# A change to a kernel

A Trainium2 kernel in raw Bass. Each change is traced through the code before it is run; then its result is given, and at the end why.

## The inputs

From the reference program:

~~~python
D_MODEL = 1024
BATCH = 1
SEQ = 256
DEPTH = 2
CHUNK = 64
GLA_HEADS = 4
GLA_DK = 64
GLA_DV = 128
GLA_RANK = 16
GLA_TAU = 16.0
RET_HEADS = 4
RET_DK = 128
RET_DV = 128
ROPE_BASE = 10000.0
D_FF = 2816
N_EXPERTS = 8
TOP_K = 2
D_FF_EXPERT = 1408
EPS = 1e-6
GLA_QK = GLA_HEADS * GLA_DK
GLA_V = GLA_HEADS * GLA_DV
RET_QK = RET_HEADS * RET_DK
RET_V = RET_HEADS * RET_DV
MIX_WIDTH = GLA_V + RET_V
IN_SPLITS = (GLA_QK, GLA_QK, GLA_V, GLA_V, GLA_RANK, RET_QK, RET_QK, RET_V, RET_V)
IN_WIDTH = sum(IN_SPLITS)
N_DENSE = (DEPTH + 1) // 2
N_MOE = DEPTH // 2
F32 = jnp.float32
CTX_LEN = 256
GRID_W = 64
MLA_HEADS = 8
QK_NOPE_DIM = 64
QK_ROPE_DIM = 32
QK_HEAD_DIM = QK_NOPE_DIM + QK_ROPE_DIM
V_HEAD_DIM = 64
Q_LORA_RANK = 256
KV_LORA_RANK = 128
MLA_OUT = MLA_HEADS * V_HEAD_DIM
CONV_DIM = 512
CONV_K = 3
D_IN = Q_LORA_RANK + KV_LORA_RANK + QK_ROPE_DIM + 3 * CONV_DIM
KV_COL_START = Q_LORA_RANK
KV_COL_END = Q_LORA_RANK + KV_LORA_RANK + QK_ROPE_DIM
N_MOD = 9
def setup_inputs(seed=0):
    out = dict(first_inputs(seed))
    for name, value in second_inputs(seed + 1).items():
        if name != "x":
            out[name + "_2"] = value
    return out
def setup_inputs(seed=0):
    import zlib
    import numpy as np
    out = dict(_drawn_inputs(seed))
    spreads = {}
    factors = {'norm_mix_g': 3.209,
     'norm_ffn_g': 2.944,
     'gla_b_alpha': 4.683,
     'gla_norm_g': 8.0,
     'ret_gn_g': 4.386,
     'ret_gn_b': 4.281,
     'ctx_2': 3.833,
     'b_ada_2': 3.21,
     'q_norm_w_2': 8.0,
     'kv_norm_w_2': 8.0}
    for name, (base, spread) in spreads.items():
        noise = np.random.default_rng([zlib.crc32(name.encode()), seed]).standard_normal(out[name].shape)
        drawn = base * np.exp(spread * noise) if base else spread * noise
        out[name] = __import__('jax').numpy.asarray(drawn.astype(out[name].dtype))
    for name, factor in factors.items():
        out[name] = (out[name] * factor).astype(out[name].dtype)
    return out
~~~

## The kernel

This version passes the check below. Parts that the changes do not touch are left out, as marked.

~~~python
import math
from contextlib import ExitStack
import numpy as np
import concourse.bass as bass
from concourse import mybir
F32 = mybir.dt.float32
F32R = mybir.dt.float32r
I32 = mybir.dt.int32
U32 = mybir.dt.uint32
ALU = mybir.AluOpType
ACT = mybir.ActivationFunctionType
AX = mybir.AxisListType
P = 128
D = 1024
KT = D // P
SEQ = 256
# ... lines 17 to 28 left out
D_FF = 2816
EXPERTS = 8
# ... lines 31 to 39 left out
ATTN_SCALE = 1.0 / math.sqrt(QK)
MOE = "ffn1.1"
MOE_BLOCKS = (2 * SEQ - EXPERTS) // P + EXPERTS
# ... lines 43 to 47 left out
MASK, GAP, BLOCKED, DIAGONAL, SLOTS, GATES = 1, 2, 3, 4, 5, 6
# ... lines 49 to 110 left out
def program(nc, a, out):
    ctx = ExitStack()
    with ctx:
# ... lines 114 to 117 left out
        def at(name, words, shape, dt=F32, where=None):
            if where is None:
                where = used[0]
                used[0] += -(-words // 8) * 8
                assert used[0] <= arena_words, (name, used[0], arena_words)
            return nc.alloc_sbuf_tensor_at(name, shape, dt, offset=arena_start + 4 * where), where
        X, _ = at("residual", 4096, [P, KT, 512])
        RING, ring_at = at("ring", 2048, [P, 4, 512])
        HN, hn_at = at("hn_split", 8192, [P, 8192], F32R)
        G, g_at = at("hidden_split", 2 * GT * 512, [P, 2 * GT * 512], F32R)
        RAW, _ = at("weights_raw", 3 * 2816, [P, 3, 2816])
        WS, ws_at = at("weights_split", 6 * FFN_GROUP, [P, 3, 2, FFN_GROUP], F32R)
        AH, ah_at = at("ada_halves", 3 * 1024, [P, 2, 4, 3 * P])
        AROW, _ = at("ada_rows", 384, [P, 3 * P])
        TAB, _ = at("tables", TABLE_W, [P, TABLE_W])
        MX, mx_at = at("mix_extra", 2048, [P, 2048])
        COLS, _ = at("vector_columns", PACKS * P, [P, PACKS * P])
        MOD1, _ = at("mod_first", 96, [P, 96])
        MOD2, _ = at("mod_second", 288, [P, 144, 2])
        COND1, _ = at("cond_first", 8, [P, KT])
        COND2, _ = at("cond_second", 16, [P, KT, 2])
        TRIG, trig_at = at("trig", 512, [P, 2, SEQ])
        CONDP1, _ = at("cond_first_padded", KT * 32, [P, KT, 32], F32, g_at + 2 * GT * 512 - 256)
        CONDP2, _ = at("cond_second_padded", KT * 32, [P, KT, 32], F32, trig_at)
        RS, _ = at("rstd", 512, [P, 512])
        AB, _ = at("norm_scale", 16, [P, KT, 2])
        HG, _ = at("half_gate", 16, [P, KT, 2])
        WAL, _ = at("w_alpha", 512, [16, DEPTH, 256])
        ROUT, _ = at("router_w", 64, [P, KT, EXPERTS])
        SMALL, _ = at("small", 96, [P, 96])
        IDX, _ = at("expert_index", 16, [P, 2, EXPERTS], U32)
        BLOCK_EXPERT, _ = at("block_expert", 16, [P, MOE_BLOCKS], I32)
        BLOCKS, _ = at("block_tables", 2 * MOE_BLOCKS, [P, 2 * MOE_BLOCKS])
        PACK, _ = at("vector_rows", 512, [P, PACKS, P], F32, mx_at)
        AF = [at(f"ada_first{i}", KT * D, [P, KT, D], F32, w)[0] for i, w in enumerate((hn_at, g_at))]
        TOKX, _ = at("token_rows", 2048, [P, 2, D], F32, g_at + KT * D)
        TOKC, _ = at("context_rows", 2048, [P, 2, D], F32, g_at + 4096)
        ROWF = [at(f"first_rows{i}", 512, [P, 512], F32, w)[0] for i, w in enumerate((trig_at, mx_at + 1280))]
        POSI, _ = at("positions", 256, [1, SEQ], I32, mx_at + 512)
        POSF, _ = at("positions_float", 256, [1, SEQ], F32, mx_at + 768)
        ANG, _ = at("angles", 768, [P, 3, SEQ], F32, mx_at + 1024)
        QT, _ = at("gla_q", 512, [P, 2, SEQ], F32, g_at)
        KG, _ = at("gla_k", 512, [P, 2, SEQ], F32, g_at + 512)
        VG, _ = at("gla_v", 1024, [P, 2, 512], F32, g_at + 1024)
        RG_G, _ = at("gla_gate", 1024, [P, 4, SEQ], F32, g_at + 2048)
        RQ, _ = at("ret_q", 1024, [P, 4, SEQ], F32, g_at + 3072)
        RK, _ = at("ret_k", 1024, [P, 4, SEQ], F32, g_at + 4096)
        RV, _ = at("ret_v", 1024, [P, 2, 512], F32, g_at + 5120)
        RG_R, _ = at("ret_gate", 1024, [P, 4, SEQ], F32, g_at + 6144)
        GA, _ = at("gla_rank", 256, [16, SEQ], F32, g_at + 7168)
        GD, _ = at("gla_decay", 3584, [P, 7, 512], F32, g_at + 7424)
        QF, _ = at("gla_products", 2048, [P, 4, 512], F32, hn_at + 2048)
        KD, _ = at("gla_key_decayed", 1024, [P, 2, 512], F32, hn_at + 6144)
        SG, _ = at("gla_state", 768, [P, 3, 2, P], F32, hn_at + 7168)
        SC, _ = at("gla_scores", 1024, [P, 8, P], F32, mx_at)
        KR, _ = at("ret_key_rows", 1024, [P, 2, 4, P], F32, mx_at + 1024)
        QD, _ = at("ret_q_decayed", 1024, [P, 4, SEQ], F32, g_at)
        SR, _ = at("ret_scores", 1024, [P, 2, 4, P], F32, g_at + 6144)
        OG, _ = at("gla_out", 1024, [P, 4, SEQ], F32, g_at + 8448)
        OR, _ = at("ret_out", 1024, [P, 4, SEQ], F32, g_at + 9472)
        SR2 = [at(f"ret_state{i}", 512, [P, 4, P], F32, g_at + w)[0] for i, w in enumerate((2048, 2560, 10496))]
        MIXG, _ = at("gla_split", 2048, [P, 2, 4, SEQ], F32R, g_at)
        MIXR, _ = at("ret_split", 2048, [P, 2, 4, SEQ], F32R, g_at + 3072)
        SQO, _ = at("out_squares", 1024, [P, 1024], F32, ring_at)
        RTO, _ = at("out_rstd", 1024, [P, 8, P], F32, ring_at + 1024)
        HROW, _ = at("token_rows_split", 4096, [P, 2, 2, D], F32R, hn_at)
        XB = [at(f"block_split{i}", 2048, [P, 2, KT, P], F32R, hn_at + 4096 + 2048 * i)[0] for i in range(2)]
        W2R, _ = at("expert_down", W2_PAIRS * 2 * D, [P, W2_PAIRS, 2, D], F32, g_at)
        HID, _ = at("block_hidden", FFN_GROUP, [P, FFN_GROUP], F32, g_at + W2_PAIRS * 2 * D)
        HIDT, _ = at("block_hidden_turned", FFN_GROUP, [P, GT, P], F32, g_at + W2_PAIRS * 2 * D + FFN_GROUP)
        RTAB, _ = at("route_tables", 2 * P, [P, 2 * P], F32, trig_at + 256)
        YS, _ = at("block_out_split", 2048, [P, 2, D], F32R, mx_at)
# ... lines 190 to 196 stand in the diff
        UP = [at(f"conv_in{i}", 516, [P, 2, 258], F32, ah_at + 1544 * i + 1024)[0] for i in range(2)]
        CQ, _ = at("latents", 1536, [P, 3, 512], F32, g_at + 6160)
        CNQ, _ = at("q_latent_split", 2048, [P, 2, 2, 512], F32R, ring_at)
        CNK, _ = at("kv_latent_split", 1024, [P, 2, 512], F32R, g_at + 10240)
        KPE, _ = at("rope_key", 512, [QK, 512], F32, mx_at)
        CY, _ = at("conv_out", 1024, [P, 2, 512], F32, mx_at + 512)
        CV = [CY[:, 0, :], CY[:, 1, :], GC[0][:, :], GC[1][:, :]]
        RS2, _ = at("rstd_kv", 512, [P, 512], F32, mx_at + 1536)
        QH, _ = at("mla_q", 4096, [QK, 8, 512], F32, g_at)
        KH, _ = at("mla_k", 4096, [QK, 8, 512], F32, g_at + 4096)
        VH, _ = at("mla_v", 2048, [P, 4, 512], F32, g_at + 8192)
        PR, _ = at("mla_probs", 2048, [P, 4, 512], F32, ring_at)
        PT = [at(f"mla_probs_t{i}", 1024, [P, 2, 4, P], F32, w)[0] for i, w in enumerate((mx_at + 512, g_at + 10240))]
        DG, _ = at("mla_sum_diagonals", 512, [P, 4, P], F32, mx_at)
        XT, _ = at("final_rows", 2048, [P, 2, D], F32, g_at)
        XF, _ = at("final_columns", 2048, [P, KT, SEQ], F32, g_at + 2048)
        PS = [ctx.enter_context(nc.psum_tensor(f"bank{i}", [P, 512], F32)) for i in range(8)]
# ... lines 214 to 233 left out
        x_updated = sem("x_updated")
# ... lines 235 to 275 left out
        S = stage
# ... lines 277 to 348 left out
        def ffn_weights(name):
            i = int(name[-1])
            if name == "ffn1.0":
                gate, upw, dn = a["ffn_w1"][0], a["ffn_w3"][0], a["ffn_w2"][0]
            else:
                x = "1" if name.startswith("ffna") else "2"
                both = a[f"w_ffn{x}_in_2"][i]
                gate, upw, dn = both[:, 0:D_FF], both[:, D_FF:2 * D_FF], a[f"w_ffn{x}_out_2"][i]
# ... lines 357 to 458 left out
        def square_tile(m, T):
            return RS[:, 0:T] if m == 0 else RING[:, 2 + m % 2, 512 - T:512]
# ... lines 461 to 467 stand in the diff
        def h_tile(k):
            return RING[:, k % 4, k // 4 * 256:k // 4 * 256 + 256]
        def up_raw(n):
            return RAW[:, (MOE_B + n // 2) % 3, n % 2 * FFN_GROUP:(n % 2 + 1) * FFN_GROUP]
        def up_split(n, part):
            return WS[:, (MOE_U + n) % 3, part, :]
# ... lines 474 to 477 left out
        def _(sp):
# ... lines 479 to 483 left out
            def load_block(n):
# ... lines 485 to 488 left out
                half = kts // 2
                if half:
                    sp.dma_start(dst[:, 0:half, :], src[:, 0:half, :]).then_inc(raw_full[n % 3], 16)
                    sp.dma_start(dst[:, half:, :], src[:, half:, :]).then_inc(raw_full[n % 3], 16)
# ... lines 493 to 498 left out
            def load_ffn(name):
                turns = FFN[name][0]
                u0, n0 = PH[name]
                gate, up, down = ffn_weights(name)
                with sp.Fori(0, turns) as g:
                    for p in range(15):
# ... lines 505 to 507 left out
                        if p < GT:
                            sp.dma_start(dst[:, 0:KT, 0:P], gate[g][:, :, p * P:(p + 1) * P]).then_inc(raw_full[s], 16)
# ... lines 510 to 514 left out
            def load_experts():
# ... lines 516 to 530 left out
                sp.wait_ge(S["moe_routed"], BLOCKED)
# ... lines 532 to 550 left out
                sp.wait_ge(split_both, MOE_U + UP_UNITS * MOE_BLOCKS)
# ... lines 552 to 578 left out
        def _(pe):
# ... lines 580 to 638 left out
            def norm(stage, T):
# ... lines 640 to 642 left out
                pick = lambda t: tab("tokpick")[:, 7 - t:7 - t + tiles]
# ... lines 644 to 655 left out
            def unit_pair(u, slot, banks, x_parts, wait_k):
# ... lines 657 to 669 left out
            def ffn(name):
# ... lines 671 to 677 left out
                with pe.Fori(0, turns) as g:
                    for p in range(30):
# ... lines 680 to 689 left out
                        else:
                            m = p - 2 * GT
                            pe.wait_ge(x_updated, g * (8 * seg) + (xu + seg * (m - 1)))
# ... lines 693 to 710 left out
            def experts():
                x, x0 = ADA[MOE], XU[MOE]
# ... lines 713 to 715 left out
                        pe.wait_ge(ada_copied, x.chunks + n)
                    ada_half_rows(7, CONDP2, h)
                def ada_turned(n):
# ... lines 719 to 738 stand in the diff
                            if b:
                                pe.wait_ge(S["moe_y_split"], 2 * b)
                            else:
                                pe.wait_ge(S["moe_routed"], SLOTS)
                        pe.wait_ge(split_both, MOE_U + n + 1)
                        for c, (c0, cn) in enumerate(UP_CHUNKS):
                            ps = PS[3 * w + c][:, 0:cn]
                            xh, xl = (XB[b % 2][:, part, k, :] for part in (0, 1))
                            wh, wl = (up_split(n, part)[:, c0:c0 + cn] for part in (0, 1))
                            mm(ps, xh, wh, start=k == 0, stop=False)
                            mm(ps, xl, wh, start=False, stop=False)
                            i = mm(ps, xh, wl, start=False, stop=k == KT - 1)
                            if c == 2:
                                i.then_inc(unit_done, 1)
                            elif v == UP_UNITS - 1:
# ... lines 754 to 761 stand in the diff
                            if v == 11:
                                ada_turned(b + 1)
                def turn(b):
                    for c, (c0, cn) in enumerate(UP_CHUNKS):
# ... lines 766 to 773 stand in the diff
                            i = pe.transpose(PS[7 if c == 1 else 6][:, f * P:(f + 1) * P], HID[:, c0 + f * P:c0 + (f + 1) * P],
                                             tab("ident"))
# ... lines 776 to 791 stand in the diff
                    for f in range(GT):
                        pe.wait_ge(S["moe_hidden_copied"], 3 * b + f // 4 + 1)
                        m = DOWN_PAIRS * b + f // 2
                        pe.wait_ge(wide_full[m % W2_PAIRS], 16 * (m // W2_PAIRS + 2))
                        for h in range(2):
                            i = mm(PS[4 + h][:, :], HIDT[:, f, :], W2R[:, m % W2_PAIRS, f % 2, h * 512:(h + 1) * 512],
                                   start=f == 0, stop=f == GT - 1)
                            if h:
# ... lines 800 to 814 stand in the diff
                    for t in range(2):
                        h = h_tile(k)[:, t * P:(t + 1) * P]
# ... lines 817 to 827 left out
                pe.wait_ge(S["moe_routed"], MASK)
                mm(PS[5][:, 0:8], tab("ones"), mask(0), start=True, stop=False)
                mm(PS[5][:, 0:8], tab("ones"), mask(1), start=False, stop=True)
                mm(PS[5][:, 8:16], BEFORE, mask(0), start=True, stop=True)
                mm(PS[5][:, 16:24], tab("ones"), mask(0), start=True, stop=False)
# ... lines 833 to 847 stand in the diff
                part = lambda k, p: (MIXG, MIXR)[k // 4][:, p, k % 4, :]
                def products(m, k):
                    w = [split_view((u0 + m) % 3, p, KT, P)[:, k, :] for p in (0, 1)]
                    i = passes(PS[m % 2][:, 0:SEQ], w, [part(k, p) for p in (0, 1)], k == order[0], k == order[-1])
# ... lines 852 to 858 left out
                for m in range(2, KT):
                    pe.wait_ge(x_updated, XU[name] + m - 1)
# ... lines 861 to 863 left out
            def out_phase(name, T):
                u0, _ = PH[name]
                seg = T // 256
                for m in range(KT):
                    pe.wait_ge(x_updated, XU[name] + seg * (m - 1))
# ... lines 869 to 1183 left out
        def _(act):
# ... lines 1185 to 1189 left out
            def split(u, slot, raw, full, used):
# ... lines 1191 to 1195 left out
                act.activation(split_view(slot, 0, kts, n), raw, ACT.Copy).then_inc(split_high, 1)
# ... lines 1197 to 1204 left out
            def ahead_loop(g, name, p):
                u0, n0 = PH[name]
                b, half = p // 2, p % 2
# ... lines 1208 to 1212 left out
            def square(m, T, updated, seg=slice(None)):
                act.wait_ge(x_updated, updated)
# ... lines 1215 to 1227 left out
            def norm_high(T, scale, shift):
                for k in range(KT):
                    scaled_[0] += 1
                    act.wait_ge(scaled, scaled_[0])
                    for h in range(T // 256):
# ... lines 1233 to 1235 left out
                        x = act.activation(RING[:, k % 4, c], RING[:, k % 4, c], ACT.Identity, bias=shift(k, h),
                                           scale=scale(k, h))
# ... lines 1238 to 1244 left out
            def ffn(name):
# ... lines 1246 to 1252 left out
                with act.Fori(0, turns) as g:
                    for p in range(30):
# ... lines 1255 to 1266 left out
                        elif p < 2 * GT:
                            act.wait_ge(drained[1], g * GT + (dr[1] + f + 1))
                            act.activation(gs(0, T)[:, f, :], RING[:, 1, 0:T], ACT.Copy).then_inc(g_high, 1)
# ... lines 1270 to 1278 left out
            def ada_parts(g, x, p):
# ... lines 1280 to 1284 left out
                for c in range(x.per):
                    if p == x.use_at[2 * c + 1] + 1:
                        act.wait_ge(ada_used, x.halves(g, c, 1) + 2)
                        act.wait_ge(ada_done, x.done(g, c - 1))
                        act.activation(AROW[:, :], PS[7 - c % 2][:, 0:ADA_COLS], ACT.Copy).then_inc(ada_copied, 1)
            def experts():
                x, x0 = ADA[MOE], XU[MOE]
# ... lines 1292 to 1295 left out
                def copy_ada(n):
                    act.wait_ge(ada_used, x.halves(n, 0, 1) + 2)
                    act.wait_ge(ada_done, x.done(n, -1))
                    act.activation(AROW[:, :], PS[7][:, 0:ADA_COLS], ACT.Copy).then_inc(ada_copied, 1)
                    if n + 1 < x.n_turns:
                        load_ada(n + 1)
                def split_up(n):
                    block = MOE_B + n // 2
# ... lines 1304 to 1314 stand in the diff
                for k in range(KT):
                    scaled_[0] += 1
                    act.wait_ge(scaled, scaled_[0])
                    act.activation(h_tile(k), h_tile(k), ACT.Identity, bias=mod1(1, 3, k), scale=ab(k, 0))\
                        .then_inc(S["route_h"], 1)
                for half in range(2):
                    act.wait_ge(S["h_turned"], half + 1)
                    for t in range(2):
                        act.activation(HROW[:, 0, t, 512 * half:512 * half + 512], PS[2 * t + half][:, :], ACT.Copy)\
                            .then_inc(S["h_row_high"], 1)
                copy_ada(0)
# ... lines 1326 to 1334 stand in the diff
                            copy_ada(b + 1)
                        split_up(UP_UNITS * b + v)
# ... lines 1337 to 1339 left out
                    for c, (c0, cn) in enumerate(UP_CHUNKS):
                        act.wait_ge(S["moe_hidden_turned"], 3 * b + c + 1)
                        act.activation(HIDT[:, 4 * c:4 * c + cn // P, :].rearrange("p a b -> p (a b)"),
# ... lines 1343 to 1361 stand in the diff
                    square(m, SEQ, x0 + KT * (MOE_BLOCKS - 1) + m + 1)
                table(ACT.Sqrt)
                last_square(MOE, x0 + KT * MOE_BLOCKS)
# ... lines 1365 to 1379 left out
            for layer in range(DEPTH):
# ... lines 1381 to 1389 left out
                if layer == 0:
                    for n in range(4):
# ... lines 1392 to 1394 left out
                        act.activation(ROWF[n % 2][:, :], PS[(7, 0)[n % 2]][:, :], ACT.Copy).then_inc(first_copied, 1)
# ... lines 1396 to 1407 left out
                def decay_exp():
                    act.wait_ge(S["decay_made"], layer + 1)
                    for dst, src, s in ((0, 3, 1.0), (1, 3, -1.0), (2, 5, 1.0)):
                        act.activation(GD[:, dst, :], GD[:, src, :], ACT.Exp, scale=s / TAU).then_inc(S["decay_exp"], 1)
                def gla_keys():
                    act.wait_ge(S["gla_keys_turned"], layer + 1)
                    act.activation(KD[:, 1, :], PS[7][:, :], ACT.Copy).then_inc(S["gla_keys_copied"], 1)
                def ret_keys():
                    act.wait_ge(S["ret_keys_turned"], layer + 1)
                    for t in range(2):
                        for h in range(HEADS):
                            act.activation(KR[:, t, h, :], PS[5 + t][:, h * P:(h + 1) * P], ACT.Copy,
                                           scale=tab("ret_key")[:, h:h + 1]).then_inc(S["ret_keys_copied"], 1)
# ... lines 1421 to 1439 left out
                def roots(ready, place, at_col, signal):
                    act.wait_ge(*ready)
                    act.activation(SMALL[:, at_col:at_col + 8], PS[4][:, place:place + 8], ACT.Sqrt, bias=tab("eps"),
                                   scale=1.0 / P).then_inc(signal, 1)
                def ret_split():
                    act.wait_ge(S["ret_weighted"], 4 * (layer + 1))
                    act.activation(MIXR[:, 0, :, :], OR[:, :, :], ACT.Copy).then_inc(S["ret_high"], 1)
# ... lines 1447 to 1454 left out
                for i in range(29):
                    ahead(u0 + i, 10 ** 9)
                    if layer == 0 and 5 <= i <= 12:
                        k = i - 5
                        act.wait_ge(x_updated, 8)
# ... lines 1460 to 1464 left out
                    if layer == 0 and 0 <= c < IN_CHUNKS:
# ... lines 1466 to 1468 left out
                        if h == 1:
                            act.wait_ge(ada_done, 4 + c)
                            act.activation(AROW[:, :], PS[4][:, 0:ADA_COLS], ACT.Copy).then_inc(ada_copied, 1)
# ... lines 1472 to 1486 left out
                for h in range(HEADS):
                    act.wait_ge(S["gla_weighted"], 4 * layer + h + 1)
                    act.activation(MIXG[:, 0, h, :], OG[:, h, :], ACT.Copy).then_inc(S["gla_high"], 1)
# ... lines 1490 to 1502 left out
            for layer in range(DEPTH):
# ... lines 1504 to 1513 left out
                def conv_gate(u, i, j, dst):
# ... lines 1515 to 1517 left out
                    act.activation(dst[j % 2][:, 0:Tq], PS[i % 2][:, 0:Tq], ACT.Copy).then_inc(drained[i % 2], 1)
                for i in range(10):
                    ahead(u0 + i, 10 ** 9)
                    if i < 3:
                        act.wait_ge(unit_done, u0 + i + 1)
                        Tu = Tq if i < 2 else T
                        act.activation(CQ[:, i, 0:Tu], PS[i % 2][:, 0:Tu], ACT.Copy).then_inc(drained[i % 2], 1)
# ... lines 1525 to 1536 left out
                    if i == 8:
                        for j, Tu in ((0, Tq), (1, Tq), (2, T)):
                            act.wait_ge(S["latent_scaled"], 3 * layer + j + 1)
                            dst = CNQ[:, 0, j, 0:Tu] if j < 2 else CNK[:, 0, :]
                            act.activation(dst, CQ[:, j, 0:Tu], ACT.Copy).then_inc(S["latent_high"], 1)
# ... lines 1542 to 1548 left out
                for i in range(2):
                    ahead(u0 + i, 10 ** 9)
                    act.wait_ge(unit_done, u0 + i + 1)
                    for h in range(4):
                        act.activation(KH[0:NOPE, 4 * i + h, :], PS[h][0:NOPE, :], ACT.Copy).then_inc(drained[h], 1)
# ... lines 1554 to 1561 left out
                def conv_split(j):
                    act.wait_ge(S["conv_made"], 4 * layer + j + 1)
                    act.activation(hn(0, Tq)[:, 4 + j, :], CV[j][:, 0:Tq], ACT.Copy).then_inc(S["conv_high"], 1)
# ... lines 1565 to 1569 left out
                for n in range(len(pairs) + 2):
                    if n < len(pairs):
                        w = 512 - pairs[n][2] * P
                        for i in (2 * n, 2 * n + 1):
# ... lines 1574 to 1579 left out
                            act.activation(PR[:, q, 0:w], PS[ATT_BANKS[q]][:, 0:w], ACT.Exp, bias=SMALL[:, 4 + q:5 + q],
                                           scale=ATTN_SCALE, accum_out=SMALL[:, 8 + q:9 + q]).then_inc(S["att_exp"], 1)
                    if n in (1, 2):
                        conv_split(n + 1)
                    if 1 <= n <= len(pairs):
                        w = 512 - pairs[n - 1][2] * P
                        for i in (2 * n - 2, 2 * n - 1):
# ... lines 1587 to 1589 left out
                            act.activation(PT[n % 2 ^ 1][:, i % 2, 0:w // P, :].rearrange("p a b -> p (a b)"),
                                           PS[5 + i % 2][:, 0:w], ACT.Copy).then_inc(S["att_copied"], 1)
                    if n >= 2 and (n - 1) % per == 0:
                        j = (n - 1) // per - 1
                        act.wait_ge(S["att_done"], done + n - 1)
                        act.activation(hn(0, Tq)[:, j, :], PS[j % 2][:, 0:Tq], ACT.Copy).then_inc(S["att_high"], 1)
# ... lines 1596 to 1600 left out
            for k in range(KT):
                act.wait_ge(turned, KT + k + 1)
                act.activation(XT[:, :, k * P:(k + 1) * P], PS[2 + k % 2][:, 0:SEQ].rearrange("p (t n) -> p t n", t=2),
                               ACT.Copy).then_inc(turned_out, 1)
# ... lines 1605 to 1608 left out
        def _(dve):
            tt, ts, stt = dve.tensor_tensor, dve.tensor_scalar, dve.scalar_tensor_tensor
# ... lines 1611 to 1626 left out
            def ahead_loop(g, name, p):
                u0, n0 = PH[name]
                b, half = p // 2, p % 2
# ... lines 1630 to 1633 left out
            def add_square(m, T, ready, added):
# ... lines 1635 to 1637 left out
                tt(RS[:, 0:T], RS[:, 0:T], square_tile(m, T), ALU.add).then_inc(square_added, 1)
            def norm_rstd(T):
# ... lines 1640 to 1643 left out
                tt(RS[:, 0:T].rearrange("p (t c) -> p t c", t=n), tab("ident").unsqueeze(1).broadcast_to([P, n, P]),
                   SMALL[:, RSTD][:, 0:n].unsqueeze(2).broadcast_to([P, n, P]), ALU.mult).then_inc(diagonal_ready, 1)
# ... lines 1646 to 1659 left out
            def norm_final(dst, gain, signal, stage=None):
                dve.wait_ge(rstd_spread, norms[0])
                for k in range(KT + 1):
                    if k < KT:
                        stt(dst[:, k, 0:SEQ], X[:, k, 0:SEQ], gain(k), PS[5][:, 0:SEQ], ALU.mult, ALU.mult).then_inc(signal, 1)
# ... lines 1665 to 1667 left out
            def residual(m, s, ps, gate, prev=None):
                if prev is not None:
                    dve.wait_ge(x_updated, prev)
                c = slice(s * 256, s * 256 + 256)
                stt(X[:, m, c], ps, gate, X[:, m, c], ALU.mult, ALU.add).then_inc(x_updated, 1)
            def ffn(name, gate):
# ... lines 1674 to 1676 left out
                dr, gh, x0 = DR[name], GH_AT[name], XU[name]
# ... lines 1678 to 1680 left out
                with dve.Fori(0, turns) as g:
                    for p in range(30):
# ... lines 1683 to 1700 left out
                        if p >= 2 * GT:
# ... lines 1702 to 1706 left out
                            for s in range(seg):
                                residual(m, s, src[:, s * 256:s * 256 + 256], gate(m, s),
                                         g * (8 * seg) + (x0 + m * seg + s - KT * seg + 1))
                        if n_ada and p == 29:
                            x = ADA[name]
                            dve.wait_ge(ada_done, x.done(g, x.per - 1))
                            if name == "ffn1.0":
                                tt(MOD1[:, bass.ds(g * 24 + 48, 24)], PS[4][:, 0:24],
                                   COLS[:, bass.ds(g * 24 + (COL["ada_b"] + 48), 24)], ALU.add).then_inc(mod_ready, 1)
                            else:
                                bias = COLS[:, bass.ds(g * n_ada + (COL["b_ada_2"] + x.first), n_ada)]
                                tt(MOD2[:, bass.ds(g * n_ada + x.first, n_ada), :],
                                   PS[4][:, 0:2 * n_ada].rearrange("p (a b) -> p a b", b=2),
                                   bias.unsqueeze(2).broadcast_to([P, n_ada, 2]), ALU.add).then_inc(mod_ready, 1)
# ... lines 1721 to 1724 left out
                dve.wait_ge(x_updated, x0 + turns * KT * seg)
            def experts(gate):
                x, x0 = ADA[MOE], XU[MOE]
# ... lines 1728 to 1732 left out
                def row_low(half):
                    for t in range(2):
                        dve.wait_ge(S["h_row_high"], 2 * half + t + 1)
# ... lines 1736 to 1750 stand in the diff
                        dve.wait_ge(S["moe_placed"], b)
                    link(ts(FIRST[:, :], SLOT_ROWS[:, 0, :], row, None, ALU.is_equal))
                    stt(PLACE[b % 2][:, :], SLOT_ROWS[:, 1, :], row, FIRST[:, :], ALU.is_equal, ALU.add).then_inc(S["moe_placed"], 1)
# ... lines 1754 to 1764 stand in the diff
                    tt(MOD2[:, ADA_TILES * n:ADA_TILES * (n + 1), :], PS[6][:, 0:2 * ADA_TILES].rearrange("p (a b) -> p a b", b=2),
                       spread(bias, ADA_TILES, 2), ALU.add).then_inc(mod_ready, 1)
                pad_cond(CONDP2, COND2[:, :, :], 2)
# ... lines 1768 to 1778 left out
                for c in range(2):
                    link(tt(choice[:, 2 * c:2 * c + 2, :], repeat(tab("iota"), 2, EXPERTS),
                            index[:, :, c:c + 1].broadcast_to([P, 2, EXPERTS]), ALU.is_equal))
                tt(r(80, 8, 2), choice[:, 0:2, :], choice[:, 2:4, :], ALU.add).then_inc(S["moe_routed"], 1)
                tt(r(280, 2), top[:, :, 1], top[:, :, 0], ALU.subtract).then_inc(S["moe_routed"], 1)
# ... lines 1784 to 1786 left out
                link(stt(blocks_of, PS[5][:, 0:8], P + 0.5, blocks_of, ALU.is_gt, ALU.add))
                link(dve.tensor_tensor_scan(upto, tab("ones")[:, 0:8], blocks_of, 0.0, ALU.mult, ALU.add))
                link(ts(r(96, 8), upto, float(P), None, ALU.mult))
                link(tt(r(128, EXPERTS, MOE_BLOCKS), spread(BLOCK_AT, MOE_BLOCKS, EXPERTS),
                        repeat(r(96, 8), MOE_BLOCKS, EXPERTS), ALU.is_ge))
                link(dve.reduce_sum(r(216, MOE_BLOCKS), r(128, EXPERTS, MOE_BLOCKS), AX.X))
                ts(BLOCK_EXPERT[:, :], r(216, MOE_BLOCKS), EXPERTS - 1.0, None, ALU.min).then_inc(S["moe_routed"], 1)
                link(tt(before, upto, blocks_of, ALU.subtract))
                link(stt(slot_of, repeat(before, 2, EXPERTS), float(P), PS[5][:, 8:24].rearrange("p (t n) -> p t n", t=2),
                         ALU.mult, ALU.add))
                for c in range(2):
# ... lines 1798 to 1809 stand in the diff
                dve.tensor_copy(SLOT_ROWS[:, :, :].rearrange("p a b -> p (a b)"), PS[4][:, :]).then_inc(S["moe_routed"], 1)
                split_up(1)
                split_up(2)
                dve.wait_ge(S["router_exp"], 1)
                link(ts(r(284, 2), r(282, 2), 1.0, None, ALU.add))
                link(dve.reciprocal(r(288, 2), r(284, 2)))
                link(tt(r(290, 2), r(282, 2), r(288, 2), ALU.mult))
                inside = r(300, MOE_BLOCKS, 4)
                link(ts(inside, SLOT_IN, -0.5, None, ALU.is_gt))
                link(stt(inside, SLOT_IN, P - 0.5, inside, ALU.is_lt, ALU.mult))
                link(tt(inside, inside, spread(r(288, 4), 4, MOE_BLOCKS), ALU.mult))
                tt(GATE_IN, inside[:, 0:2, :], inside[:, 2:4, :], ALU.add).then_inc(S["moe_routed"], 1)
                dve.wait_ge(S["moe_routed"], GATES)
                for b in range(MOE_BLOCKS):
# ... lines 1824 to 1826 left out
                        add_modulation(b + 1)
                    for c, (c0, cn) in enumerate(UP_CHUNKS):
# ... lines 1829 to 1852 stand in the diff
                b = MOE_BLOCKS - 1
                for k in range(KT):
                    if k >= 2:
                        add_square(k - 1, SEQ, SQ[MOE][0] + k, SQ[MOE][1] + k - 2)
                    dve.wait_ge(S["moe_scattered"], 4 * b + k // 2 + 1)
                    residual(k, 0, PS[(2, 3, 0, 1)[k // 2]][:, k % 2 * SEQ:(k % 2 + 1) * SEQ], gate(k), x0 + KT * (b - 1) + k + 1)
                dve.wait_ge(x_updated, x0 + KT * MOE_BLOCKS)
            def out_phase(name, T, gate):
                u0, u1 = PH[name][0], ends[name][0]
                seg = T // 256
                for u in range(u0, u1):
# ... lines 1864 to 1868 left out
                    for s in range(seg):
                        residual(m, s, PS[(0 if name[:4] == "out1" else 2) + m % 2][:, s * 256:s * 256 + 256], gate(m, s))
                dve.wait_ge(x_updated, XU[name] + KT * seg)
# ... lines 1872 to 1878 left out
            def token_columns(banks, at_token, done):
                for b in range(4):
                    dve.wait_ge(turned, done + b + 1)
                    dve.tensor_copy(X[:, 2 * b:2 * b + 2, at_token:at_token + SEQ],
                                    PS[banks[b]][:, :].rearrange("p (k t) -> p k t", k=2)).then_inc(x_updated, 1)
# ... lines 1884 to 1893 left out
            tt(MOD1[:, 0:16], PS[4][:, ADA_COLS:ADA_COLS + 16], col("ada_b", 0, 16), ALU.add).then_inc(mod_ready, 1)
# ... lines 1895 to 1913 left out
            for layer in range(DEPTH):
# ... lines 1915 to 1928 left out
                def gate_abs():
# ... lines 1930 to 1935 left out
                    stt(GD[:, 5, :], GD[:, 4, :], -1.0, GD[:, 4, :], ALU.mult, ALU.max).then_inc(S["gate_abs"], 1)
                def decay():
# ... lines 1938 to 1942 left out
                    tt(GD[:, 5, :].rearrange("p (c t) -> p c t", t=CHUNK), b[:, :, CHUNK - 1:CHUNK].broadcast_to([P, 8, CHUNK]),
                       b, ALU.subtract).then_inc(S["decay_made"], 1)
                def gla_products():
# ... lines 1946 to 1950 left out
                    stt(QF[:, 0, :], q, s, GD[:, 0, :], ALU.mult, ALU.mult).then_inc(S["gla_products"], 1)
                    tt(QF[:, 1, :], k, GD[:, 1, :], ALU.mult).then_inc(S["gla_products"], 1)
                    stt(QF[:, 2, :], q, s, GD[:, 1, :], ALU.mult, ALU.mult).then_inc(S["gla_products"], 1)
# ... lines 1954 to 2031 left out
                def ret_centre():
                    dve.wait_ge(S["ret_means"], layer + 1)
                    for j in range(2):
                        o = OR[:, 2 * j:2 * j + 2, :].rearrange("p a b -> p (a b)")
                        stt(o, PS[5 + j][:, :], -1.0 / P, o, ALU.mult, ALU.add).then_inc(S["ret_centred"], 1)
# ... lines 2037 to 2258 left out
def kernel(**inputs):
# ... lines 2260 to 2265 left out
    pick = np.zeros((EXPERTS, EXPERTS, P), np.float32)
    pick[np.arange(EXPERTS), np.arange(EXPERTS)] = 1.0
# ... lines 2268 to 2274 left out
~~~

## The check

Each version is built for the chip and then run in the instruction-level simulator with its race detector on. The run must end, and the outputs must be finite and agree with the reference within bounds. A version can fail by a data race, a semaphore race, a deadlock, NaN or inf, wrong values, a read of memory that it has not written, or a refusal by the build. The simulator fills memory that was never written with NaN and refuses most reads of bytes that still belong to an earlier tile.

## Change 1, to the kernel above

~~~diff
--- before.py
+++ after.py
@@ -190,7 +190,7 @@
         ROUTE, _ = at("routing", 512, [P, 512], F32, mx_at)
         SLOT_ROWS, _ = at("slot_rows", 512, [P, 2, SEQ], F32, ring_at)
         PLACE = [at(f"block_place{i}", 256, [P, SEQ], F32R, ring_at + 512 + 256 * i)[0] for i in range(2)]
-        PICK = [at(f"block_pick{i}", 256, [P, 2, P], F32R, ring_at + 1024 + 256 * i)[0] for i in range(2)]
+        PICK, _ = at("block_pick", 512, [P, 2, 2 * P], F32R, ring_at + 1024)
         FIRST, _ = at("first_choice_place", 256, [P, SEQ], F32, ring_at + 1536)
         GB = [at(f"conv_gate_b{i}", 512, [P, 512], F32, ah_at + 1544 * i)[0] for i in range(2)]
         GC = [at(f"conv_gate_c{i}", 512, [P, 512], F32, ah_at + 1544 * i + 512)[0] for i in range(2)]
@@ -461,7 +461,7 @@
         ROOT, RSTD, DUMMY = slice(80, 84), slice(84, 88), slice(88, 89)
         SLOT_IN = SMALL[:, 0:4 * MOE_BLOCKS].rearrange("p (c b) -> p c b", c=4)
         GATE_IN = SMALL[:, 4 * MOE_BLOCKS:6 * MOE_BLOCKS].rearrange("p (t b) -> p t b", t=2)
-        SLOT_GATE = SMALL[:, 6 * MOE_BLOCKS:6 * MOE_BLOCKS + 2]
+        SLOT_GATE = SMALL[:, 6 * MOE_BLOCKS:6 * MOE_BLOCKS + 4]
         BEFORE, SLOT_NUMBER = RTAB[:, 0:P], RTAB[:, P:2 * P]
         BLOCK_AT, BLOCK_ROW = BLOCKS[:, 0:MOE_BLOCKS], BLOCKS[:, MOE_BLOCKS:2 * MOE_BLOCKS]
         MOE_U, MOE_B = PH[MOE]
@@ -719,20 +719,26 @@
                     pe.wait_ge(ada_copied, x.chunks + n + 1)
                     pe.wait_ge(mod_ready, x.mods + n)
                     ada_columns(0, AROW, ADA_TILES, 2, 6)
-                def gather(b):
-                    pe.wait_ge(S["moe_picked"], 2 * (b + 1))
-                    for half in range(2):
-                        for k in range(4 * half, 4 * half + 4):
-                            for n in range(4):
-                                t, part = n // 2, n % 2
-                                i = mm(PS[half][:, k % 4 * P:(k % 4 + 1) * P], HROW[:, part, t, k * P:(k + 1) * P],
-                                       PICK[b % 2][:, t, :], start=n == 0, stop=n == 3)
-                        i.then_inc(S["moe_gathered"], 1)
+                def gather(b, n):
+                    pe.wait_ge(S["moe_picked"], b + n)
+                    for k in range(KT):
+                        for i in range(4):
+                            t, part = i // 2, i % 2
+                            x = mm(PS[k // 2 if n == 2 else k // 4][:, k % (4 // n) * n * P:(k % (4 // n) + 1) * n * P],
+                                   HROW[:, part, t, k * P:(k + 1) * P], PICK[:, t, 0:n * P], start=i == 0, stop=i == 3)
+                        if k % 4 == 3:
+                            x.then_inc(S["moe_gathered"], 1)
+                def slot_gates(b, n):
+                    for i in range(n):
+                        for t in range(2):
+                            x = mm(PS[7][:, i:i + 1], PICK[:, t, i * P:(i + 1) * P].bitcast(F32), GATE_IN[:, t, b + i:b + i + 1],
+                                   start=t == 0, stop=t == 1)
+                    x.then_inc(S["moe_gate_sum"], 1)
                 def up(b):
                     for v in range(UP_UNITS):
                         n, k, w = UP_UNITS * b + v, v // 2, v % 2
                         if v == 0:
-                            pe.wait_ge(S["moe_x_split"], 2 * (b + 1))
+                            pe.wait_ge(S["moe_x_split"], 2 + (b + 1) // 2 * 4)
                             if b > 1:
                                 pe.wait_ge(x_updated, x0 + KT * (b - 1))
                         if v == 1:
@@ -754,8 +760,7 @@
                                 i.then_inc(S["moe_up_part"], 1)
                         if b + 1 < x.n_turns:
                             if v == 1:
-                                if b:
-                                    pe.wait_ge(S["moe_gate_copied"], b)
+                                pe.wait_ge(S["moe_gate_copied"], (b + 1) // 2 + 1)
                                 ada_rows(b + 1, 0)
                             if v == 6:
                                 ada_rows(b + 1, 1)
@@ -766,8 +771,8 @@
                         pe.wait_ge(S["moe_hidden"], 3 * b + c + 1)
                         if c == 0 and b < x.n_turns:
                             pe.wait_ge(mod_ready, x.mods + min(b + 2, x.n_turns))
-                        if c == 1 and b:
-                            pe.wait_ge(S["moe_gate_copied"], b)
+                        if c == 1:
+                            pe.wait_ge(S["moe_gate_copied"], (b + 1) // 2 + 1)
                         if c == 2:
                             pe.wait_ge(S["moe_hidden_copied"], 3 * b + 1)
                         for f in range(cn // P):
@@ -776,16 +781,14 @@
                         i.then_inc(S["moe_hidden_turned"], 1)
                         if c == 0 and b:
                             pe.wait_ge(S["moe_silu"], 3 * b + 3)
-                            scatter(b - 1, (2, 3, 2, 3))
-                def scatter(b, banks):
+                            scatter(b - 1)
+                def scatter(b):
                     pe.wait_ge(S["moe_y_split"], 2 * (b + 1))
                     pe.wait_ge(S["moe_placed"], b + 1)
                     for q in range(4):
-                        if q >= 2 and banks[q] == banks[q - 2]:
-                            pe.wait_ge(x_updated, x0 + KT * b + 2 * (q - 1))
                         for k in (2 * q, 2 * q + 1):
                             for part in range(2):
-                                i = mm(PS[banks[q]][:, k % 2 * SEQ:(k % 2 + 1) * SEQ], YS[:, part, k * P:(k + 1) * P],
+                                i = mm(PS[(2, 3, 0, 1)[q]][:, k % 2 * SEQ:(k % 2 + 1) * SEQ], YS[:, part, k * P:(k + 1) * P],
                                        PLACE[b % 2][:, :], start=part == 0, stop=part == 1)
                         i.then_inc(S["moe_scattered"], 1)
                 def down(b):
@@ -800,15 +803,11 @@
                                 i.then_inc(S["moe_down"], 1)
                             elif f == GT - 1:
                                 i.then_inc(S["moe_y_part"], 1)
-                        if f == 4:
-                            if b == 0:
-                                pe.wait_ge(S["moe_routed"], GATES)
-                            for t in range(2):
-                                i = mm(PS[7][:, 0:1], PICK[b % 2][:, t, :].bitcast(F32), GATE_IN[:, t, b:b + 1],
-                                       start=t == 0, stop=t == 1)
-                            i.then_inc(S["moe_gate_sum"], 1)
-                        if f == 5 and b + 1 < MOE_BLOCKS:
-                            gather(b + 1)
+                        if f == 5 and b % 2 == 0 and b + 1 < MOE_BLOCKS:
+                            if b:
+                                pe.wait_ge(x_updated, x0 + KT * b)
+                            gather(b + 1, 2)
+                            slot_gates(b + 1, 2)
                 pe.wait_ge(small_loaded, 32)
                 for k in range(KT):
                     pe.wait_ge(S["route_h"], k + 1)
@@ -833,15 +832,17 @@
                 mm(PS[5][:, 16:24], BEFORE, mask(1), start=False, stop=True).then_inc(S["moe_products"], 1)
                 ada_turned(0)
                 pe.wait_ge(S["h_row_split"], 4)
-                gather(0)
+                gather(0, 1)
                 pe.wait_ge(S["moe_routed"], DIAGONAL)
                 mm(PS[4][:, 0:SEQ], tab("ones"), RS[:, 0:SEQ], start=True, stop=True)
                 mm(PS[4][:, SEQ:512], tab("ones"), FIRST[:, :], start=True, stop=True).then_inc(S["moe_products"], 1)
+                pe.wait_ge(S["moe_routed"], GATES)
+                slot_gates(0, 1)
                 for b in range(MOE_BLOCKS):
                     up(b)
                     turn(b)
                     down(b)
-                scatter(MOE_BLOCKS - 1, (2, 3, 0, 1))
+                scatter(MOE_BLOCKS - 1)
             def out1(name, layer):
                 u0, _ = PH[name]
                 order = (4, 5, 6, 7, 0, 1, 2, 3)
@@ -1304,11 +1305,19 @@
                     act.wait_ge(raw_full[block % 3], 32 * (block // 3 + 1))
                     act.wait_ge(unit_done, MOE_U + n - 2)
                     act.activation(up_split(n, 0), up_raw(n), ACT.Copy).then_inc(split_high, 1)
-                def block_high(b):
+                def block_high(b, n):
                     for half in range(2):
-                        act.wait_ge(S["moe_gathered"], 2 * b + half + 1)
-                        act.activation(XB[b % 2][:, 0, 4 * half:4 * half + 4, :].rearrange("p a b -> p (a b)"),
-                                       PS[half][:, :], ACT.Copy).then_inc(S["moe_x_high"], 1)
+                        act.wait_ge(S["moe_gathered"], (b + n) // 2 * 2 + half + 1)
+                        for bank in ((half,) if n == 1 else (2 * half, 2 * half + 1)):
+                            for i in range(n):
+                                act.activation(XB[(b + i) % 2][:, 0, 4 // n * bank:4 // n * (bank + 1), :],
+                                               PS[bank][:, :].rearrange("p (k i s) -> p k i s", i=n, s=P)[:, :, i, :], ACT.Copy)\
+                                    .then_inc(S["moe_x_high"], 1)
+                def slot_gates(b, n):
+                    act.wait_ge(S["moe_gate_sum"], (b + n) // 2 + 1)
+                    for i in range(n):
+                        x = act.activation(SLOT_GATE[:, (b + i) % 4:(b + i) % 4 + 1], PS[7][:, i:i + 1], ACT.Copy)
+                    x.then_inc(S["moe_gate_copied"], 1)
                 act.dma_start(RTAB[:, :], a["tables"][:, TABLE_W:TABLE_W + ROUTE_W]).then_inc(route_loaded, 16)
                 act.dma_start(BLOCKS[:, :], a["tables"][:, TABLE_W + ROUTE_W:]).then_inc(route_loaded, 16)
                 load_ada(0)
@@ -1326,9 +1335,10 @@
                 act.wait_ge(S["moe_routed"], GAP)
                 act.activation(ROUTE[:, 282:284], ROUTE[:, 280:282], ACT.Exp).then_inc(S["router_exp"], 1)
                 table(ACT.Silu)
-                block_high(0)
+                block_high(0, 1)
                 for n in range(3):
                     split_up(n)
+                slot_gates(0, 1)
                 for b in range(MOE_BLOCKS):
                     for v in range(3, UP_UNITS):
                         if v == 11 and b + 1 < x.n_turns:
@@ -1343,19 +1353,19 @@
                                        PS[7 if c == 1 else 6][:, 0:cn], ACT.Copy).then_inc(S["moe_hidden_copied"], 1)
                     if b + 1 < MOE_BLOCKS:
                         split_up(UP_UNITS * (b + 1))
-                    act.wait_ge(S["moe_gate_sum"], b + 1)
-                    act.activation(SLOT_GATE[:, b % 2:b % 2 + 1], PS[7][:, 0:1], ACT.Copy).then_inc(S["moe_gate_copied"], 1)
                     if b + 1 < MOE_BLOCKS:
-                        block_high(b + 1)
+                        if b % 2 == 0:
+                            block_high(b + 1, 2)
+                            slot_gates(b + 1, 2)
                         split_up(UP_UNITS * (b + 1) + 1)
                         split_up(UP_UNITS * (b + 1) + 2)
-                    act.wait_ge(S["moe_gate_copied"], b + 1)
+                    act.wait_ge(S["moe_gate_copied"], (b + 1) // 2 + 1)
                     if b:
                         act.wait_ge(S["moe_scattered"], 4 * b)
                     for h in range(2):
                         act.wait_ge(*((S["moe_down"], GT * (b + 1)) if h else (S["moe_y_part"], b + 1)))
                         act.activation(YS[:, 0, h * 512:(h + 1) * 512], PS[4 + h][:, :], ACT.Copy,
-                                       scale=SLOT_GATE[:, b % 2:b % 2 + 1]).then_inc(S["moe_y_high"], 1)
+                                       scale=SLOT_GATE[:, b % 4:b % 4 + 1]).then_inc(S["moe_y_high"], 1)
                 u0 = next_split[0] = PH["ffna.0"][0]
                 ahead(u0 - 1, u0 + 2)
                 for m in range(7):
@@ -1736,15 +1746,14 @@
                         c = slice(512 * half, 512 * half + 512)
                         tt(HROW[:, 1, t, c], PS[2 * t + half][:, :], HROW[:, 0, t, c].bitcast(F32), ALU.subtract)\
                             .then_inc(S["h_row_split"], 1)
-                def pick(b):
-                    if b >= 2:
-                        dve.wait_ge(S["moe_gathered"], 2 * (b - 1))
-                        dve.wait_ge(S["moe_gate_sum"], b - 1)
+                def pick(b, i, n):
+                    if b:
+                        dve.wait_ge(S["moe_gate_sum"], (b - i + n) // 2)
                     for t in range(2):
-                        p = PICK[b % 2][:, t, :]
+                        p = PICK[:, t, i * P:(i + 1) * P]
                         link(ts(p, SLOT_NUMBER, SLOT_IN[:, t, b:b + 1], None, ALU.is_equal))
-                        stt(p, SLOT_NUMBER, SLOT_IN[:, 2 + t, b:b + 1], p.bitcast(F32), ALU.is_equal, ALU.add)\
-                            .then_inc(S["moe_picked"], 1)
+                        x = stt(p, SLOT_NUMBER, SLOT_IN[:, 2 + t, b:b + 1], p.bitcast(F32), ALU.is_equal, ALU.add)
+                    x.then_inc(S["moe_picked"], 1)
                 def place(b):
                     row = BLOCK_ROW[:, b:b + 1]
                     if b:
@@ -1754,11 +1763,16 @@
                 def split_up(n):
                     dve.wait_ge(split_high, MOE_U + n + 1)
                     tt(up_split(n, 1), up_raw(n), up_split(n, 0).bitcast(F32), ALU.subtract).then_inc(split_both, 1)
-                def block_low(b):
-                    for half in range(2):
-                        dve.wait_ge(S["moe_x_high"], 2 * b + half + 1)
-                        xh, xl = (XB[b % 2][:, part, 4 * half:4 * half + 4, :].rearrange("p a b -> p (a b)") for part in (0, 1))
-                        tt(xl, PS[half][:, :], xh.bitcast(F32), ALU.subtract).then_inc(S["moe_x_split"], 1)
+                def block_low(b, n):
+                    highs_ = 0 if b == 0 else 2 + 8 * ((b - 1) // 2)
+                    for bank in range(2 * n):
+                        for i in range(n):
+                            highs_ += 1
+                            dve.wait_ge(S["moe_x_high"], highs_)
+                            xh, xl = (XB[(b + i) % 2][:, part, 4 // n * bank:4 // n * (bank + 1), :] for part in (0, 1))
+                            x = tt(xl, PS[bank][:, :].rearrange("p (k i s) -> p k i s", i=n, s=P)[:, :, i, :], xh.bitcast(F32),
+                                   ALU.subtract)
+                        x.then_inc(S["moe_x_split"], 1)
                 def add_modulation(n):
                     dve.wait_ge(ada_done, x.done(n, 0))
                     bias = COLS[:, COL["b_ada_2"] + ADA_TILES * n:COL["b_ada_2"] + ADA_TILES * (n + 1)]
@@ -1798,12 +1812,12 @@
                     link(tt(r(248, 8, 4)[:, 2 * c:2 * c + 2, :], choice[:, 2 * c:2 * c + 2, :], slot_of, ALU.mult))
                 link(dve.reduce_sum(r(228, 4), r(248, 8, 4), AX.X))
                 link(tt(SLOT_IN, spread(r(228, 4), 4, MOE_BLOCKS), repeat(BLOCK_AT, 4, MOE_BLOCKS), ALU.subtract))
-                pick(0)
+                pick(0, 0, 1)
                 row_low(1)
                 for c, dst in ((0, RS[:, 0:SEQ]), (1, FIRST[:, :])):
                     i = tt(dst.rearrange("p (a b) -> p a b", a=2), repeat(tab("ident"), 2, P), spread(r(228 + 2 * c, 2), 2, P), ALU.mult)
                 i.then_inc(S["moe_routed"], 1)
-                block_low(0)
+                block_low(0, 1)
                 add_modulation(0)
                 split_up(0)
                 dve.wait_ge(S["moe_products"], SPREAD)
@@ -1829,24 +1843,26 @@
                         dve.wait_ge(S["moe_silu"], 3 * b + c + 1)
                         dve.wait_ge(*((S["moe_up_part"], 2 * b + c + 1) if c < 2 else (unit_done, MOE_U + UP_UNITS * (b + 1))))
                         tt(HID[:, c0:c0 + cn], HID[:, c0:c0 + cn], PS[3 + c][:, 0:cn], ALU.mult).then_inc(S["moe_hidden"], 1)
-                    if b + 1 < MOE_BLOCKS:
-                        pick(b + 1)
+                    if b + 1 < MOE_BLOCKS and b % 2 == 0:
+                        pick(b + 1, 0, 2)
+                        pick(b + 2, 1, 2)
                     if b:
                         for k in range(KT):
                             dve.wait_ge(S["moe_scattered"], 4 * (b - 1) + k // 2 + 1)
-                            residual(k, 0, PS[2 + k // 2 % 2][:, k % 2 * SEQ:(k % 2 + 1) * SEQ], gate(k),
+                            residual(k, 0, PS[(2, 3, 0, 1)[k // 2]][:, k % 2 * SEQ:(k % 2 + 1) * SEQ], gate(k),
                                      x0 + KT * (b - 2) + k + 1 if b > 1 else None)
                     if b + 1 < MOE_BLOCKS:
                         split_up(UP_UNITS * (b + 1))
-                        block_low(b + 1)
+                        if b % 2 == 0:
+                            block_low(b + 1, 2)
                         split_up(UP_UNITS * (b + 1) + 1)
                         split_up(UP_UNITS * (b + 1) + 2)
                     place(b)
-                    dve.wait_ge(S["moe_gate_copied"], b + 1)
+                    dve.wait_ge(S["moe_gate_copied"], (b + 1) // 2 + 1)
                     for h in range(2):
                         dve.wait_ge(S["moe_y_high"], 2 * b + h + 1)
                         c = slice(h * 512, (h + 1) * 512)
-                        stt(YS[:, 1, c], PS[4 + h][:, :], SLOT_GATE[:, b % 2:b % 2 + 1], YS[:, 0, c].bitcast(F32),
+                        stt(YS[:, 1, c], PS[4 + h][:, :], SLOT_GATE[:, b % 4:b % 4 + 1], YS[:, 0, c].bitcast(F32),
                             ALU.mult, ALU.subtract).then_inc(S["moe_y_split"], 1)
                 u0 = next_split[0] = PH["ffna.0"][0]
                 ahead(u0 - 1, u0 + 2)
~~~

### Trace

1. Hunks in order.
- Buffers: PICK becomes one [P,2,256] tile on the same words, ring 1024..1536. SLOT_GATE grows from 2 to 4 columns of SMALL.
- PE: `gather(b, n)` makes one or two blocks in banks 0-1 or 0-3. `slot_gates(b, n)` writes PS[7][:, 0:n]. Waits on moe_x_split, moe_gate_copied and moe_picked are renumbered. Scatter always uses banks 2,3,0,1 and loses its x_updated wait. Down gathers only at even b, and if b is not 0 after an x_updated wait. The first gates precede the loop.
- ACT: `block_high(b, n)` reads each bank n times. `slot_gates` copies to SLOT_GATE. The YS scale column is b % 4.
- DVE: `pick(b, i, n)`, `block_low(b, n)`, residual banks 2,3,0,1, and the renumbered gate wait.

2. Sizes. MOE_BLOCKS = 504//128 + 8 = 11. SLOT_IN takes columns 0:44, GATE_IN 44:66 and SLOT_GATE 66:70, while ROOT starts at 80. PICK is 512 words, as the two old tiles were, so space is unchanged. The last pair is made at b=8 for blocks 9 and 10, and no pick reaches block 11.

3. Does pick(0,0,1) hit live data? It writes ring words 1024..1152 and 1280..1408, and the latter lie in h_tile(6), which the old pick(0) spared. The DVE reads PS[5] counts before the pick. The PE makes them after its h_tile loop, and matmuls complete in program order. The exact DVE wait is left out, but `link(stt(blocks_of, PS[5]...` needs those products. At the end, squares 2, 4 and 6 use ring 1280..1536, and each follows an x_updated of block 10, long after gather(9,2). Both overlaps are ordered.

4. Picks and gathers. moe_picked is 1 after block 0, then 3, 5, ..., 11. `wait_ge(S["moe_picked"], b + n)` asks 1, 3, 5, ..., 11. PICK reuse waits for `(b - i + n) // 2`: blocks 1 and 2 ask 1, blocks 3 and 4 ask 2, blocks 9 and 10 ask 5. Gate sums number 1 after block 0 and 2 after pair 1-2, and each is issued behind the gather that reads the same PICK. Columns 128:256 are first read after pick(2,1,2), so nothing unwritten is read.

5. Gather addressing. For n=2, k=5: bank 2, columns 256:512, and the rhs is 256 wide. For n=1, k=5: bank 1, columns 128:256. Each group closes before the next starts in its bank, so clearing the written bits loses no partial sum. moe_gathered goes 2, 4, ..., 12. block_high asks 1,2 at b=0, 3,4 at b=1 and 11,12 at b=9, which agree.

6. Split counts. ACT raises moe_x_high by 2, then by 8 per pair. DVE starts from 0, 2, 10, ..., 34 and walks bank then i, like ACT. moe_x_split is 2, 6, 10, ..., 22. up asks 2 for b=0, 6 for b=1 and 2, and 22 for b=10. XB[0] is overwritten for block 2 during b=0, but ACT has by then waited moe_hidden_turned 3, which follows up(0) in PE order. The view `p (k i s)` yields [P,2,128] against XB[:, 0, 2*bank:2*bank+2, :], so shapes agree.

7. Banks 0-3. gather(1,2) follows moe_hidden 3, hence the silu and multiply reads. gather(3,2) waits x_updated x0+16, after all residuals of block 1. scatter(b-1) follows moe_silu 3b+3 and moe_hidden 3b+1, which free 0-2 and 3. Its four banks are distinct, so the dropped reuse wait protected nothing here. up(2) waits x0+8. The final scatter waits moe_y_split 22, and DVE issues those after the block 9 residuals.

8. Bank 7 and gates. gate_sum and gate_copied each reach 1, then 2 at pair 1-2, and 6 at pair 9-10. Users ask `(b + 1) // 2 + 1`: b=0 asks 1, b=1 and 2 ask 2, b=10 asks 6. The pair's gate matmuls come at f=5, where moe_hidden_copied 3b+2 has released PS[7]. ada_rows waits for the copy. SLOT_GATE: blocks 3,4 take columns 3,0 during b=2. DVE's read of column 0 ended with moe_y_split 2, awaited in scatter(0), before gate sum 3. Blocks 5,6 take columns 1,2 after scatter(3). No column is overwritten early.

9. Is there a cycle at the start? PE now waits GATES before up(0). DVE reaches GATES after split_up 0..2 and router_exp. ACT supplies router_exp, block_high(0,1) and the three splits before its own slot_gates wait. At b=2, DVE's pick(3) needs gate sum 2 from down(0), its residuals need scatter(1) from turn(2), and PE then sees x0+16. The waits descend in time, with no cycle.

10. Same-bank reads by two engines in the split of a pair. ACT at b=0 runs, for bank 0, i=0 then i=1, each with `.then_inc(S["moe_x_high"], 1)`, giving 3 and then 4. DVE runs `highs_ += 1`, `dve.wait_ge(S["moe_x_high"], highs_)`, so its first subtraction waits only for 3 and then reads PS[0] for i=0. Does anything keep ACT off PS[0] at that moment? After the i=0 copy ACT goes straight to the i=1 copy of that bank, with no wait in between. In the single-block form DVE waits for the whole-bank copy while ACT moves to the other bank.

11. Both instructions span 128 partitions. The Trainium skill's PSUM page says a ScalarE read with a VectorE read on one bank × quadrant raises PSUM_COLLISION, even at disjoint columns, and the readers mostly get wrong data. Here the columns are disjoint (i=0 against i=1), the bank is one, and no semaphore separates the pair. It can repeat for banks 1, 2 and 3 and for every pair of blocks when DVE is ready at the first increment. The split_high wait before block_low is met by a copy ACT issues before block_high, so it gives no protection.

12. Other neighbours. The single increment in `pick` and per bank in block_low sits on the last instruction of a strict FIFO engine, so it covers the earlier one. The low-part subtraction has one PSUM and one SBUF input, which is legal. GATE_IN is read only after GATES.

13. Weighing. Counts, reuse and start-up all close, and the arithmetic stays right. The remaining fault is the unordered ACT and DVE reads of one PSUM bank in block_high and block_low for n=2, met first at b=0. No value would be wrong by data dependence alone, so the doubt is whether the check reports a bank conflict between two reads. On the stated chip rule a bank conflict is forecast.

Verdict before the run: it fails with a data race (chance of passing: 45 in 100).

### Result

The version failed with a data race.

~~~text
PsumBankConflict: PSUM bank conflict (core 0): DVE READ(bank0) and the earlier Activation READ(bank0) both use PSUM bank 0, partitions 0-31, and nothing orders them: the earlier instruction is Activation instruction #515 and engine DVE is only synchronized with Activation instructions through #514.
Prior Instruction I-17061 : ACT Activation out=[dt.float32r@block_split0_113_set:[[2048, 128], [1, 256]]] in=[dt.float32@bank0_set+128:[[512, 128], [256, 2], [1, 128]], 0, 1, 0] func=ActivationFunctionType.Copy  update:S[moe_x_high]++1
Current Instruction I-21611 : DVE TensorTensor wait:S[moe_x_high]>=3 out=[dt.float32r@block_split1_114_set+1024:[[2048, 128], [1, 256]]] in=[dt.float32@bank0_set:[[512, 128], [256, 2], [1, 128]], dt.float32@block_split1_114_set:[[2048, 128], [1, 256]]] op=AluOpType.subtract 
~~~

## Trying a fix

Steps 10 and 11 found it: DVE's subtraction waits only for moe_x_high 3, through Activation #514, while #515, the bank0+128 copy, may still read bank 0. This repair counts all n copies of a bank before its first subtraction; the wait in `block_low` serves every pair.

~~~diff
--- before.py
+++ after.py
@@ -1767,7 +1767,7 @@
                     highs_ = 0 if b == 0 else 2 + 8 * ((b - 1) // 2)
                     for bank in range(2 * n):
+                        highs_ += n
+                        dve.wait_ge(S["moe_x_high"], highs_)
                         for i in range(n):
-                            highs_ += 1
-                            dve.wait_ge(S["moe_x_high"], highs_)
                             xh, xl = (XB[(b + i) % 2][:, part, 4 // n * bank:4 // n * (bank + 1), :] for part in (0, 1))
                             x = tt(xl, PS[bank][:, :].rearrange("p (k i s) -> p k i s", i=n, s=P)[:, :, i, :], xh.bitcast(F32),
~~~

For block 0 the waits stay 1 and 2. The first pair waits 4, 6, 8 and 10, and the last pair ends at 42, the total that ACT raises. ACT finishes both copies of a bank first and then works on another bank. ACT waits for no split in `block_high`, so no cycle arises. The remaining risk is a second fault in the banks, ring words or gate columns that this early conflict hid. Chance of passing: 84 in 100.

The patched version passed the check.

The run confirms that waiting for both copies of a bank orders DVE's reads behind ACT's, and that no second fault shows in the simulator; the patched version was not run on a chip. It cures the fault and gives up only the overlap of the first subtraction with the second copy of the same bank. Raising `moe_x_high` once per bank, on ACT's last copy, with the counts renumbered, would be another place to mend.

## Why change 1 failed

The deciding rule is per bank and 32-partition quadrant, whatever the columns, and it takes in reads against reads. It comes from the message and from the Trainium skill's page on PSUM. In the kernel before the change one ACT copy took the whole bank, so its increment covered ACT's read there. A chip would be harmed too: the page measured ScalarE reads against VectorE reads raising the error, with mostly wrong data (this kernel there: not run).

The trace in hindsight. Steps 10 and 11 decided it. Step 3 leans on an unprinted DVE wait, as it says. Step 7's "hence the silu" reads of the banks rest on left-out lines too, without saying so. Step 13's doubt, whether two reads are reported as a conflict, is settled: they are. The patched version differs from the failing one only in `block_low` and passed, so the counts and reuses closed in steps 2 to 9 raised nothing in the simulator. The trace named no second fault.

To carry over. When one engine's whole-bank PSUM read is split into several reads with an increment each, check that every access of the other engine to the same bank and 32-partition quadrant is ordered against each of them, as by a wait for the last one, even if both only read and their columns are disjoint.
